# A change to a kernel

A Trainium2 kernel in Tile. Each change is traced through the code before it is run; then its result is given, and at the end why.

## The reference

~~~python
import jax, jax.numpy as jnp
from jax import lax
import numpy as np
D_MODEL = 1024
BATCH = 1
SEQ = 1024
DEPTH = 1
DEC_BATCH = 1
DEC_SEQ = 512
PAST_LEN = 128
HEAD_DIM = 64
DIL_PAIRS = ((128, 1), (512, 4), (2048, 16))
HEADS_PER_DIL = 4
N_ATTN_HEADS = HEADS_PER_DIL * len(DIL_PAIRS)
ATTN_WIDTH = N_ATTN_HEADS * HEAD_DIM
N_GMLP_GROUPS = 4
GMLP_GROUP_DIM = 64
GMLP_WIDTH = N_GMLP_GROUPS * GMLP_GROUP_DIM
GMLP_CHUNK = 128
MIX_WIDTH = ATTN_WIDTH + GMLP_WIDTH
IN_WIDTH = 3 * ATTN_WIDTH + 2 * GMLP_WIDTH
D_FF = ((-(-8 * D_MODEL // 3) + 255) // 256) * 256
N_MOD = 6
RMS_EPS = 1e-6
LN_EPS = 1e-5
NEG_INF = -1e30
kernel_name = "hybrid_dilated_attn_gmlp_encoder"
def rms_norm(x, g):
    x32 = x.astype(jnp.float32)
    y = x32 * lax.rsqrt(jnp.mean(x32 * x32, axis=-1, keepdims=True) + RMS_EPS)
    return (y * g.astype(jnp.float32)).astype(x.dtype)
def alibi_slopes():
    return 2.0 ** (-8.0 * jnp.arange(1, N_ATTN_HEADS + 1, dtype=jnp.float32) / N_ATTN_HEADS)
def dilated_window_attention(q, k, v, dil, n_side, slopes):
    B, S, H, E = q.shape
    L = S // dil
    nb = -(-L // n_side)
    Lp = nb * n_side
    def to_classes(t):
        return t.reshape(B, L, dil, H, E).transpose(0, 2, 1, 3, 4)
    qc, kc, vc = to_classes(q), to_classes(k), to_classes(v)
    qb = jnp.pad(qc, ((0, 0), (0, 0), (0, Lp - L), (0, 0), (0, 0))).reshape(B, dil, nb, n_side, H, E)
    def windows(t):
        tp = jnp.pad(t, ((0, 0), (0, 0), (n_side, Lp - L + n_side), (0, 0), (0, 0)))
        tp = tp.reshape(B, dil, nb + 2, n_side, H, E)
        return jnp.concatenate([tp[:, :, :-2], tp[:, :, 1:-1], tp[:, :, 2:]], axis=3)
    kw, vw = windows(kc), windows(vc)
    a = jnp.arange(n_side)
    c = jnp.arange(3 * n_side)
    blk = jnp.arange(nb)
    rel = c[None, :] - n_side - a[:, None]
    key_idx = blk[:, None] * n_side - n_side + c[None, :]
    valid = (jnp.abs(rel)[None] <= n_side) & ((key_idx >= 0) & (key_idx < L))[:, None, :]
    bias = -slopes[:, None, None] * (dil * jnp.abs(rel)).astype(jnp.float32)[None]
    s = jnp.einsum('bdnqhe,bdnkhe->bdnhqk', qb, kw, preferred_element_type=jnp.float32) * (E ** -0.5)
    s = jnp.where(valid[None, None, :, None], s + bias[None, None, None], NEG_INF)
    lse = jax.nn.logsumexp(s, axis=-1)
    p = jnp.exp(s - lse[..., None])
    o = jnp.einsum('bdnhqk,bdnkhe->bdnqhe', p.astype(v.dtype), vw)
    o = o.reshape(B, dil, Lp, H, E)[:, :, :L].transpose(0, 2, 1, 3, 4).reshape(B, S, H, E)
    lse = lse.transpose(0, 1, 2, 4, 3).reshape(B, dil, Lp, H)[:, :, :L].transpose(0, 2, 1, 3).reshape(B, S, H)
    return o, lse
def chunked_spatial_gating(u, v, w_s, b_s, ln_g):
    B, S, _ = u.shape
    u = jax.nn.gelu(u)
    v = jax.nn.gelu(v).reshape(B, S // GMLP_CHUNK, GMLP_CHUNK, N_GMLP_GROUPS, GMLP_GROUP_DIM)
    v32 = v.astype(jnp.float32)
    mu = jnp.mean(v32, axis=-1, keepdims=True)
    var = jnp.mean(jnp.square(v32 - mu), axis=-1, keepdims=True)
    vn = (v32 - mu) * lax.rsqrt(var + LN_EPS) * ln_g.astype(jnp.float32).reshape(N_GMLP_GROUPS, GMLP_GROUP_DIM)
    sv = jnp.einsum('gts,bnsgc->bntgc', w_s.astype(jnp.float32), vn) \
        + b_s.astype(jnp.float32).T[None, None, :, :, None]
    return u * sv.reshape(B, S, GMLP_WIDTH).astype(u.dtype)
def encoder_layer(x, c, w_ada, b_ada, g_pre_mix, w_in, w_s, b_s, g_gmlp, w_out,
                  g_post_mix, g_pre_ffn, w_gu, w_down, g_post_ffn):
    B, S, D = x.shape
    mod = (jnp.dot(jax.nn.silu(c), w_ada) + b_ada)[:, None, :]
    sh1, sc1, gt1, sh2, sc2, gt2 = jnp.split(mod, N_MOD, axis=-1)
    h = rms_norm(x, g_pre_mix) * (1.0 + sc1) + sh1
    proj = jnp.dot(h, w_in)
    A = ATTN_WIDTH
    q = proj[..., :A].reshape(B, S, N_ATTN_HEADS, HEAD_DIM)
    k = proj[..., A:2 * A].reshape(B, S, N_ATTN_HEADS, HEAD_DIM)
    v = proj[..., 2 * A:3 * A].reshape(B, S, N_ATTN_HEADS, HEAD_DIM)
    gu = proj[..., 3 * A:3 * A + GMLP_WIDTH]
    gv = proj[..., 3 * A + GMLP_WIDTH:]
    slopes = alibi_slopes()
    outs, lses = [], []
    for gi, (window, dil) in enumerate(DIL_PAIRS):
        hs = slice(gi * HEADS_PER_DIL, (gi + 1) * HEADS_PER_DIL)
        o, l = dilated_window_attention(q[:, :, hs], k[:, :, hs], v[:, :, hs], dil,
                                        window // (2 * dil), slopes[hs])
        outs.append(o)
        lses.append(l)
    wts = jax.nn.softmax(jnp.stack(lses, axis=0), axis=0)
    attn = jnp.concatenate([(wts[gi][..., None] * outs[gi]).astype(x.dtype) for gi in range(len(DIL_PAIRS))],
                           axis=2).reshape(B, S, ATTN_WIDTH)
    gm = chunked_spatial_gating(gu, gv, w_s, b_s, g_gmlp)
    mix = jnp.dot(jnp.concatenate([attn, gm], axis=-1), w_out)
    x = x + gt1 * rms_norm(mix, g_post_mix)
    h = rms_norm(x, g_pre_ffn) * (1.0 + sc2) + sh2
    gate, up = jnp.split(jnp.dot(h, w_gu), 2, axis=-1)
    f = jnp.dot(jax.nn.silu(gate) * up, w_down)
    return x + gt2 * rms_norm(f, g_post_ffn)
def setup_inputs(seed: int = 0) -> dict:
    key = jax.random.key(seed)
    ks = jax.random.split(key, 18)
    f32 = jnp.float32
    nrm = lambda k, shape, s: jax.random.normal(k, shape, f32) * s
    gain = lambda k, shape: 1.0 + 0.02 * jax.random.normal(k, shape, f32)
    return {
        "x_prompt": jax.random.normal(ks[0], (BATCH, SEQ, D_MODEL), f32),
        "x_sample": jax.random.normal(ks[1], (DEC_BATCH, DEC_SEQ, D_MODEL), f32),
        "c_prompt": jax.random.normal(ks[2], (BATCH, D_MODEL), f32),
        "c_sample": jax.random.normal(ks[3], (DEC_BATCH, D_MODEL), f32),
        "w_ada": nrm(ks[4], (DEPTH, D_MODEL, N_MOD * D_MODEL), 0.5 * D_MODEL ** -0.5),
        "b_ada": nrm(ks[5], (DEPTH, N_MOD * D_MODEL), 0.02),
        "g_pre_mix": gain(ks[6], (DEPTH, D_MODEL)),
        "w_in": nrm(ks[7], (DEPTH, D_MODEL, IN_WIDTH), D_MODEL ** -0.5),
        "w_s": nrm(ks[8], (DEPTH, N_GMLP_GROUPS, GMLP_CHUNK, GMLP_CHUNK), GMLP_CHUNK ** -0.5),
        "b_s": gain(ks[9], (DEPTH, N_GMLP_GROUPS, GMLP_CHUNK)),
        "g_gmlp": gain(ks[10], (DEPTH, GMLP_WIDTH)),
        "w_out": nrm(ks[11], (DEPTH, MIX_WIDTH, D_MODEL), MIX_WIDTH ** -0.5),
        "g_post_mix": gain(ks[12], (DEPTH, D_MODEL)),
        "g_pre_ffn": gain(ks[13], (DEPTH, D_MODEL)),
        "w_gu": nrm(ks[14], (DEPTH, D_MODEL, 2 * D_FF), D_MODEL ** -0.5),
        "w_down": nrm(ks[15], (DEPTH, D_FF, D_MODEL), D_FF ** -0.5),
        "g_post_ffn": gain(ks[16], (DEPTH, D_MODEL)),
    }
def reference(x_prompt, x_sample, c_prompt, c_sample, w_ada, b_ada, g_pre_mix, w_in, w_s, b_s,
              g_gmlp, w_out, g_post_mix, g_pre_ffn, w_gu, w_down, g_post_ffn):
    y_prompt, y_sample = x_prompt, x_sample
    for l in range(DEPTH):
        params = (w_ada[l], b_ada[l], g_pre_mix[l], w_in[l], w_s[l], b_s[l], g_gmlp[l], w_out[l],
                  g_post_mix[l], g_pre_ffn[l], w_gu[l], w_down[l], g_post_ffn[l])
        y_prompt = encoder_layer(y_prompt, c_prompt, *params)
        y_sample = encoder_layer(y_sample, c_sample, *params)
    return (y_prompt, y_sample)
_drawn_inputs = setup_inputs
def setup_inputs(seed=0):
    import zlib
    import numpy as np
    out = dict(_drawn_inputs(seed))
    spreads = {}
    factors = {'g_pre_mix': 6.865,
     'b_s': 30.847,
     'g_gmlp': 28.344,
     'g_post_mix': 8.0,
     'g_pre_ffn': 19.714,
     'g_post_ffn': 33.803}
    for name, (base, spread) in spreads.items():
        noise = np.random.default_rng([zlib.crc32(name.encode()), seed]).standard_normal(out[name].shape)
        drawn = base * np.exp(spread * noise) if base else spread * noise
        out[name] = __import__('jax').numpy.asarray(drawn.astype(out[name].dtype))
    for name, factor in factors.items():
        out[name] = (out[name] * factor).astype(out[name].dtype)
    return out
~~~

## The kernel

This version passes the check below. Parts that the changes do not touch are left out, as marked.

~~~python
import math
from contextlib import ExitStack
import numpy as np
import concourse.bass as bass
import concourse.tile as tile
from concourse import bass_isa, mybir
F32 = mybir.dt.float32
F32R = mybir.dt.float32r
AF = mybir.ActivationFunctionType
ALU = mybir.AluOpType
AX = mybir.AxisListType
PSUM = bass.MemoryType.PSUM
DRAM = bass.MemoryType.DRAM
RED = bass_isa.ReduceOp
D = 1024
KC = 8
NG = 3
TG = 512
DFF = 2816
NJ = DFF // 128
RMS_EPS = 1e-6
LN_EPS = 1e-5
NEG = -1e30
GELU_C = math.sqrt(2.0 / math.pi)
GELU_A = 0.044715
def alibi(h):
    return float(np.float32(2.0) ** (np.float32(-8.0) * np.float32(h + 1) / np.float32(12)))
def distance_tables():
    k = np.arange(128)[:, None]
    out = []
    w = np.arange(256)[None, :]
    d = np.abs(w - 64 - k)
    out.append(np.where(d <= 64, -d, NEG))
    n = np.arange(128)[None, :]
    d = np.abs(n - k)
    out.append(np.where((n - k) % 2 == 0, -8 * d, NEG))
    out.append(np.where((n - k) % 4 == 0, -4 * d, NEG))
    return np.concatenate([np.asarray(o, np.float32) for o in out], axis=1)
def v3(ap, w):
    return ap.rearrange("p (a b) -> p a b", b=w)
def weave(a, b):
    todo = [a, b]
    while todo:
        g = todo.pop(0)
        try:
            next(g)
        except StopIteration:
            continue
        todo.append(g)
        yield
class Group:
    def __init__(self, halves, st, c):
        self.halves = halves
        self.n = TG * len(halves)
        self.st = st
        self.nt = self.n // 128
        self.c = c
class Layer:
    def __init__(self, tc, ctx, a):
        self.tc = tc
        self.nc = tc.nc
        self.a = a
        self.P = Group([0, 1], 8, 0)
        self.S = Group([2], 4, 1)
        pool = lambda name, **kw: ctx.enter_context(tc.tile_pool(name=name, bufs=1, **kw))
        self.cp = pool("cp")
        self.sb = pool("sb")
        self.ps = pool("ps", space=PSUM)
        self.dr = pool("dr", space=DRAM)
        self.mix = self.dr.tile([NG, KC, 128, TG], F32, name="mix")
        self.rden = self.dr.tile([NG, 2, 128, TG], F32, name="rden")
        self.x1 = self.dr.tile([NG, 128, KC, TG], F32, name="x1")
        self.hid = self.dr.tile([2, NJ, 128, TG], F32, name="hid")
        self.ops = self.dr.tile([7, 4, 128, TG], F32, name="ops")
        self.h = {}
        self.rs2 = {}
        self.den = {}
        self.pending = []
        self.wlo = 0
        self.ready = {}
        self.ada_due = -RATE[3]
        self.back = []
        self.ada = iter(())
    BUFS = dict(wraw=4, whl=4, h=16, sc=6, sd=2, qk=6, v=3, st=2, vm=2, ta=3, tb=2, xc=3, acc=2, rs=2, rq=4, gs=2)
    def t(self, tag, shape, dt=F32):
        return self.sb.tile(shape, dt, tag=tag, name=tag, bufs=self.BUFS[tag])
    def t4(self, tag, dt=F32):
        return self.t(tag, [128, 1024], dt)
    def t2(self, tag, dt=F32):
        return self.t(tag, [128, 512], dt)
    PBUFS = dict(mm=4, st=2, pv=2)
    def p(self, tag):
        return self.ps.tile([128, 512], F32, tag="p" + tag, name="p" + tag, bufs=self.PBUFS[tag])
    def tick(self, n):
        if n < 0:
            self.flush()
        while n and self.back:
            if next(self.back[0], self) is self:
                self.back.pop(0)
            else:
                n -= 1
    def flush(self):
        todo, self.pending = self.pending, []
        with self.tc.high_priority(offset=1):
            for f in todo:
                f()
    def split(self, hi, lo, src, eng=None):
        self.nc.scalar.copy(hi, src)
        (eng or self.nc.vector).tensor_tensor(out=lo, in0=src, in1=hi.bitcast(F32), op=ALU.subtract)
    def weights(self, src, n=1024, share=0, tag="whl"):
        ws = []
        for o in range(0, n, 512):
            e = min(512, n - o)
            w = self.t(tag, [128, 2, 512], F32R)
            raw = self.t2("wraw")
            self.nc.sync.dma_start(out=raw[:, :e], in_=src[:, o:o + e])
            self.wlo = (self.wlo + share) % 4
            eng = self.nc.gpsimd if self.wlo < share else self.nc.vector
            self.split(w[:, 0, :e], w[:, 1, :e], raw[:, :e], eng)
            ws.append(w)
        return ws
    def mm(self, out, lhsT, rhs, start, stop=True):
        self.nc.tensor.matmul(out, lhsT, rhs, start=start, stop=stop, skip_group_check=True)
    def mm3(self, out, w, kcs, hs, first=True, last=True):
        n = len(kcs)
        assert len(hs) == n
        for i, (k, hk) in enumerate(zip(kcs, hs)):
            o = slice(128 * (k % 4), 128 * (k % 4) + 128)
            wh, wl = w[k // 4][:, 0, o], w[k // 4][:, 1, o]
            self.mm(out, wh, hk[:, 0], first and i == 0, False)
            self.mm(out, wh, hk[:, 1], False, False)
            self.mm(out, wl, hk[:, 0], False, last and i == n - 1)
    def square_sum(self, squares):
        nc = self.nc
        acc = self.t2("acc")
        for i, sq in enumerate(squares):
            if i == 0:
                sq(acc)
            else:
                t = self.t2("ta")
                sq(t)
                nc.vector.tensor_tensor(out=acc, in0=acc, in1=t, op=ALU.add)
        return acc
    def rms(self, ss, keep=True):
        with self.tc.high_priority(offset=1):
            return self.rms_now(ss, keep)
    def rms_now(self, ss, keep):
        nc = self.nc
        ss = ss if isinstance(ss, list) else [ss]
        n = ss[0].shape[-1] // 128
        ps = self.p("st")
        for j, s in enumerate(ss):
            for i in range(n):
                self.mm(ps[:, 2 * i:2 * i + 2], s[:, 128 * i:128 * i + 128], self.ones.broadcast_to((128, 2)),
                        i == 0 and j == 0, j == len(ss) - 1)
        y = self.t("rq", [128, 4])[:, :n]
        nc.vector.tensor_scalar(out=y, in0=ps[:, 0:2 * n:2], scalar1=1.0 / D, scalar2=RMS_EPS, op0=ALU.mult, op1=ALU.add)
        nc.gpsimd.tensor_tensor(out=y, in0=y, in1=self.half8[:, :n], op=ALU.pow)
        return self.spread(y, keep) if keep is not None else y
    def spread(self, y, keep):
        nc = self.nc
        n = y.shape[-1]
        dg = self.t2("tb")
        ps = self.p("st")
        for i in range(n):
            o = slice(128 * i, 128 * i + 128)
            nc.scalar.activation(dg[:, o], self.ident, AF.Copy, scale=y[:, i:i + 1])
            self.mm(ps[:, o], self.ones.broadcast_to((128, 128)), dg[:, o], i == 0)
        if not keep:
            return ps
        rs = self.t("rs", [128, 512])
        nc.scalar.copy(rs, ps)
        return rs
    def load_chunk(self, src, tag="xc"):
        x = self.t2(tag)
        self.nc.sync.dma_start(out=x, in_=src)
        return x
    def constants(self):
        nc, a, cp = self.nc, self.a, self.cp
        self.par = cp.tile([128, 96], F32, name="par")
        nc.sync.dma_start(out=self.par, in_=a["par"])
        self.cst = cp.tile([128, 642], F32, name="cst")
        nc.scalar.dma_start(out=self.cst[:, 0:128], in_=a["cst"][:, 0:128])
# ... lines 184 to 192 left out
        self.mod = cp.tile([128, 6, 8, 2], F32, name="mod")
        self.G = [cp.tile([128, 8, 2], F32, name=f"G{i}") for i in range(4)]
        self.ones = cp.tile([128, 1], F32, name="ones")
        nc.gpsimd.memset(self.ones, 1.0)
        self.ones64 = cp.tile([128, 64], F32, name="ones64")
        nc.gpsimd.memset(self.ones64, 1.0)
        self.half8 = cp.tile([128, 8], F32, name="half8")
        nc.gpsimd.memset(self.half8, -0.5)
        self.row = cp.tile([128, 264], F32, name="row")
        self.sil = cp.tile([128, 8, 2], F32, name="sil")
        th = cp.tile([128, 8, 2], F32, name="th")
        nc.scalar.activation(th, cT, AF.Tanh, scale=0.5)
        nc.vector.scalar_tensor_tensor(out=th, in0=th, scalar=1.0, in1=cT, op0=ALU.add, op1=ALU.mult)
        nc.vector.tensor_scalar(out=self.sil, in0=th, scalar1=0.5, scalar2=None, op0=ALU.mult)
        self.silz = cp.tile([128, 8, 32], F32, name="silz")
        nc.vector.memset(self.silz, 0.0)
        nc.vector.tensor_copy(self.silz[:, :, 0:2], self.sil)
    def gmlp_constants(self):
        wraw = self.t2("xc")
        self.nc.sync.dma_start(out=wraw, in_=self.a["ws"])
        self.wsp = self.t("qk", [128, 4, 2, 128], F32R)
        self.split(self.wsp[:, :, 0], self.wsp[:, :, 1], v3(wraw, 128))
    def finish_mod(self, m, ks):
        nc = self.nc
        for g in range(2):
            nc.vector.tensor_tensor(out=self.mod[:, m, ks, g], in0=self.mod[:, m, ks, g],
                                    in1=self.b_ada[:, m, ks], op=ALU.add)
            i, gain, one = {1: (0, 0, 1.0), 2: (1, 1, 0.0), 4: (2, 2, 1.0), 5: (3, 3, 0.0)}.get(m, (None,) * 3)
            if i is not None:
                nc.vector.scalar_tensor_tensor(out=self.G[i][:, ks, g], in0=self.mod[:, m, ks, g], scalar=one,
                                               in1=self.gains[gain][:, ks], op0=ALU.add, op1=ALU.mult)
    def turned(self, ps, n, tag="tb"):
        e = self.t2(tag)
        self.nc.scalar.copy(e, ps)
        for i in range(n):
            self.mm(ps[:, 2 * i:2 * i + 2], e[:, 128 * i:128 * i + 128], self.sel, i == 0)
        return ps[:, 0:2 * n]
    def ada_load(self, ch):
        ws = []
        for pc in range(4):
            tag = ("h", "h", "qk", "vm" if pc < 2 else "sd")[ch]
            w = v3(self.t(tag, [128, 1536 if tag == "sd" else 1024])[:, 0:1024], 512)
            self.nc.sync.dma_start(out=w, in_=self.a["wada1"][ch, pc])
            ws.append(w)
        return ws
# ... lines 238 to 276 left out
    def x_stats(self, load):
        nc = self.nc
        def sq(kc):
            def f(out):
                nc.scalar.activation(out, load(kc), AF.Square)
            return f
        return self.rms(self.square_sum([sq(kc) for kc in range(KC)]))
    def x_stats_behind(self, load, rs, gi):
        nc = self.nc
        acc = self.t2("acc")
        for kc in range(KC):
            x = load(kc)
            if kc == 0:
                nc.scalar.activation(acc, x, AF.Square)
            else:
                nc.scalar.activation(x, x, AF.Square)
                nc.vector.tensor_tensor(out=acc, in0=acc, in1=x, op=ALU.add)
            yield
        rs[gi] = self.rms(acc)
    def alongside(self, g):
        self.back.insert(0, weave(self.back.pop(0), g) if self.back else g)
    def modulate(self, load, rs, G, sh, c, hs, eng):
        nc = self.nc
        eng = [nc.gpsimd if e == 'P' else nc.vector for e in eng]
        for kc in range(KC):
            x = load(kc)
            t = self.t2("tb")
            nc.vector.tensor_tensor(out=t, in0=x, in1=rs, op=ALU.mult)
            h = self.t("h", [128, 2, 512], F32R)
            nc.scalar.activation(t, t, AF.Identity, bias=sh[:, kc, c:c + 1], scale=G[:, kc, c:c + 1])
            self.split(h[:, 0], h[:, 1], t, eng[kc % len(eng)])
            hs.append(h)
            yield
    def chunks(self, src):
        return lambda kc: self.load_chunk(src[:, kc])
    def resident_tiles(self, src, tags):
        ts = []
        for i, tag in enumerate(tags):
            t = self.t(tag, [128, 2, 512])
            self.nc.sync.dma_start(out=t, in_=src[:, 2 * i:2 * i + 2])
            ts.append(t)
        return ts
    def resident(self, src, tags):
        ts = self.resident_tiles(src, tags)
        return lambda kc: ts[kc // 2][:, kc % 2]
    def make_h(self, gi, rs, load, eng):
        self.h[gi] = []
        return self.modulate(load, rs, self.G[0], self.mod[:, 0], 0 if gi < 2 else 1, self.h[gi], eng)
    def project(self, grp, tiles, steps, between=None):
        ws = [self.ready.pop(ti, None) or self.weights(self.a["win"][ti], share=SHARE[grp.c]) for ti, _, _ in tiles]
        for hf, gi in enumerate(grp.halves):
# ... lines 328 to 346 left out
        ps = [self.p("mm") for _ in tiles]
        for kc in range(KC):
# ... lines 349 to 356 left out
        for p, (_, evac, after) in zip(ps, tiles):
# ... lines 358 to 363 left out
    def more_ada(self, n):
        self.ada_due += n
        while self.ada_due >= 1:
            self.ada_due -= 1
            next(self.ada, None)
    def classes(self, grp, g):
        return (1, 4, grp.st)[g]
    def by_class(self, grp, g, t):
        return t[:, :grp.n].rearrange("p (n c) -> p c n", c=self.classes(grp, g))
    def qk_tile(self, grp, sp, g, keep, what):
        nc = self.nc
        T = []
        def evac(hf, ps):
            if not T:
                T.append(self.t4("qk"))
                keep[what] = T[0]
            c = self.classes(grp, g)
            k = 512 // c
            dst = T[0][:, :grp.n].rearrange("p (c n) -> p c n", c=c)[:, :, k * hf:k * hf + k]
            src = ps.rearrange("p (n c) -> p c n", c=c)
            if what == "Q":
                nc.scalar.activation(dst, src, AF.Copy, scale=0.125)
            else:
                nc.vector.tensor_copy(dst, src)
        return evac
    def window(self, grp, T):
        lo, hi = 128 * T - 64, 128 * T + 192
        return max(lo, 0), min(hi, grp.n), lo
    def biased(self, out, table, slope, ps):
        self.nc.vector.scalar_tensor_tensor(out=out, in0=table, scalar=slope, in1=ps, op0=ALU.mult, op1=ALU.add)
    def scores(self, grp, sp, g, keep, sc):
        Q, K = keep["Q"], keep["K"]
        rows = [slice(0, 64), slice(64, 128)]
        slopes = [alibi(4 * g + 2 * sp + a) for a in range(2)]
        if g == 0:
# ... lines 399 to 401 left out
            for j in range(nt // 2):
                ps = [self.p("st") for _ in range(2)]
                for i in range(2):
                    T = 2 * j + i
# ... lines 406 to 433 left out
        else:
            if grp is self.P:
                for a in range(2):
                    sc[a][2] = self.t4("sc")
            elif g == 1:
                for a in range(2):
                    both = self.t4("sc")
                    sc[a][1], sc[a][2] = both[:, 0:512], both[:, 512:1024]
            if g == 2:
                tab, f = self.D2 if grp is self.P else self.D2s, 1.0
            else:
                tab, f = self.D0[:, 64:192], 4.0
            for b in range(grp.nt // 4):
                ps = [self.p("st") for _ in range(2)]
                for i in range(4):
                    c = 128 * (4 * b + i)
                    for a, r in enumerate(rows):
                        self.mm(ps[a][:, 128 * i:128 * i + 128], K[r, c:c + 128], Q[r, c:c + 128], i == 0)
                for a in range(2):
                    self.biased(v3(sc[a][g][:, 512 * b:512 * b + 512], 128),
                                tab[:, None, :].broadcast_to((128, 4, 128)), f * slopes[a], v3(ps[a], 128))
    def v_tile(self, grp, g, out):
        nc = self.nc
        vT = []
        def evac(hf, ps):
            if not vT:
                vT.append(self.t4("vm"))
            nc.scalar.copy(vT[0][:, 512 * hf:512 * hf + 512], ps)
        def tokens(i):
            if g == 0:
                return slice(128 * i, 128 * i + 128)
            if g == 1 and grp is self.P:
                o = 512 * (i % 2) + i // 2
                return slice(o, 512 * (i % 2) + 512, 4)
            return slice(i, grp.n, grp.st)
        def after():
            v = self.t4("v")
            out[g] = v
            for b in range(grp.nt // 4):
                ps = self.p("st")
                for i in range(4):
                    nc.tensor.transpose(ps[:, 128 * i:128 * i + 128], vT[0][:, tokens(4 * b + i)], self.ident)
                nc.scalar.copy(v[:, 512 * b:512 * b + 512], ps)
        return evac, after
    def reduce_keys(self, grp, sc, x):
        nc = self.nc
        tt = lambda o, i0, i1: nc.vector.tensor_tensor(out=o, in0=i0, in1=i1, op=ALU.max)
        n = grp.n
        s0 = sc[0]
        m = len(s0)
        vs = [t.rearrange("p (t h w) -> p t h w", h=2, w=128) for t in s0]
        nc.vector.tensor_copy(x[:, 0:64], s0[0][:, 64:128])
        nc.vector.tensor_copy(x[:, n - 64:n], s0[-1][:, 896:960])
        for i in range(m):
            o = 64 + 512 * i
            tt(v3(x[:, o:o + 384], 128), vs[i][:, 0:3, 1], vs[i][:, 1:4, 0])
            if i + 1 < m:
                tt(x[:, o + 384:o + 512], vs[i][:, 3, 1], vs[i + 1][:, 0, 0])
        yield
        x1, x2 = self.by_class(grp, 1, x), self.by_class(grp, 2, x)
        if grp is self.P:
            v = sc[1].rearrange("p (r b w) -> p r b w", r=4, b=2)
            for bk in range(2):
# ... lines 497 to 503 left out
    def minus_max(self, grp, sc, M):
        nc = self.nc
        def sub(o, m):
            nc.vector.tensor_tensor(out=o, in0=o, in1=m, op=ALU.subtract)
        n = grp.n
        s0 = sc[0]
        for i, t in enumerate(s0):
            v = t.rearrange("p (t h w) -> p t h w", h=2, w=128)
            q = 512 * i
# ... lines 513 to 515 left out
            else:
                sub(v[:, 0:4, 0], v3(M[:, q - 64:q + 448], 128))
            if i == len(s0) - 1:
                sub(v[:, 0:3, 1], v3(M[:, q + 64:q + 448], 128))
                sub(t[:, 896:960], M[:, n - 64:n])
            else:
                sub(v[:, 0:4, 1], v3(M[:, q + 64:q + 576], 128))
            e0, e1 = (64 if i == 0 else 0), (960 if i == len(s0) - 1 else 1024)
            nc.scalar.activation(t[:, e0:e1], t[:, e0:e1], AF.Exp)
            yield
        M1, M2 = self.by_class(grp, 1, M), self.by_class(grp, 2, M)
        if grp is self.P:
            v = sc[1].rearrange("p (r b w) -> p r b w", r=4, b=2)
            for bk in range(2):
                sub(v[:, :, bk], M1[:, :, 64 * bk:64 * bk + 192])
        else:
            sub(v3(sc[1], 128), M1)
        nc.scalar.activation(sc[1], sc[1], AF.Exp)
        yield
        sub(v3(sc[2], 128), M2)
        nc.scalar.activation(sc[2], sc[2], AF.Exp)
        yield
    def softmax(self, grp, sc):
        x = self.t4("st")
        yield from self.reduce_keys(grp, sc, x)
        self.nc.gpsimd.partition_all_reduce(x[:, :grp.n], x[:, :grp.n], channels=128, reduce_op=RED.max)
        yield
        yield from self.minus_max(grp, sc, x)
    def pieces(self, grp, g, b, sc):
        out = []
        if g == 0:
            for T in range(grp.nt):
                q0, q1, base = self.window(grp, T)
                a0, a1 = max(q0, 512 * b), min(q1, 512 * b + 512)
                if a0 < a1:
                    o = 256 * (T % 4) + a0 - base
                    out.append((T, a0, a1, [sc[a][0][T // 4][:, o:o + a1 - a0] for a in range(2)]))
        elif g == 1 and grp is self.P:
            for r in (2 * b, 2 * b + 1):
                for bk in range(2):
                    q0 = 256 * r + 64 * bk
                    o = 384 * r + 192 * bk
                    out.append((2 * r + bk, q0, q0 + 192, [sc[a][1][:, o:o + 192] for a in range(2)]))
        else:
            for i in range(4 * b, 4 * b + 4):
                o = 128 * i
                out.append((i, o, o + 128, [sc[a][g][:, o:o + 128] for a in range(2)]))
        return out
    def values(self, grp, sp, sc, vs, den):
        nc = self.nc
        for g in range(3):
            c = self.classes(grp, g)
            u = self.t4("vm")
            for b in range(grp.nt // 4):
                pn, pd = self.p("pv"), self.p("pv")
                for n, (i, q0, q1, ps) in enumerate(self.pieces(grp, g, b, sc)):
                    q = slice(q0 - 512 * b, q1 - 512 * b)
                    for out, lhs in ((pn, [vs[g][:, 128 * i + 64 * a:128 * i + 64 * a + 64] for a in range(2)]),
                                     (pd, [self.ones64] * 2)):
                        for a in range(2):
                            self.mm(out[64 * a:64 * a + 64, q], lhs[a], ps[a], n == 0)
                    yield
                k = c // (grp.nt // 4)
                def nat(t):
                    if g == 0:
                        return t[:, 512 * b:512 * b + 512]
                    return t[:, :grp.n].rearrange("p (n c) -> p c n", c=c)[:, k * b:k * b + k]
                seen = (lambda t: t) if g == 0 else (lambda t: t.rearrange("p (c n) -> p c n", c=k))
                with self.tc.high_priority(offset=1):
                    nc.scalar.copy(nat(u), seen(pn))
                    if g == 0:
                        nc.vector.tensor_copy(nat(den), pd)
                    else:
                        nc.vector.tensor_tensor(out=nat(den), in0=nat(den), in1=seen(pd), op=ALU.add)
            for hf, gi in enumerate(grp.halves):
                nc.sync.dma_start(out=self.mix[gi, 2 * g + sp], in_=u[:, 512 * hf:512 * hf + 512])
            yield
    def attention_slot(self, grp, sp, steps, between=None, start=None):
        sc = [{}, {}]
        vs = {}
        tiles = []
        for g in range(3):
            keep = {}
            evq, evk = (self.qk_tile(grp, sp, g, keep, w) for w in "QK")
            tiles.append((9 * sp + 3 * g, evq, lambda: None))
            tiles.append((9 * sp + 3 * g + 1, evk, lambda g=g, keep=keep: self.scores(grp, sp, g, keep, sc)))
        def behind():
            while len(vs) < 3:
                yield
            yield from weave(self.softmax(grp, sc[0]), self.softmax(grp, sc[1]))
            den = self.t4("st")
            yield from self.values(grp, sp, sc, vs, den)
            for hf, gi in enumerate(grp.halves):
                d = den[:, 512 * hf:512 * hf + 512]
                self.nc.vector.reciprocal(out=d, in_=d)
                if grp is self.P and sp:
                    self.den[gi] = d
                else:
                    self.nc.sync.dma_start(out=self.rden[gi, sp], in_=d)
                yield
        for g in range(3):
            evac, after = self.v_tile(grp, g, vs)
            tiles.append((9 * sp + 3 * g + 2, evac, after))
        if start:
            tiles = [tiles[i] for i in FIRST]
        tiles[-1] = tiles[-1][:2] + ((lambda f=tiles[-1][2]: (f(), self.back.append(behind()))),)
        tiles = [[t] for t in tiles]
        if start:
            first = self.project_first(grp, [t[0] for t in tiles[:4]], steps)
            start(first)
            for _ in first:
                pass
            tiles = tiles[4:]
        if between:
            tiles[:2] = [tiles[0] + tiles[1]]
        for t in tiles:
            self.project(grp, t, steps, between if t is tiles[0] else None)
    def gelu2(self, ps, tag):
        nc = self.nc
        t = self.t2(tag)
        nc.scalar.activation(t, ps, AF.Square)
        nc.scalar.activation(t, t, AF.Copy, bias=GELU_C, scale=GELU_A * GELU_C)
        nc.vector.tensor_tensor(out=t, in0=t, in1=ps, op=ALU.mult)
        nc.scalar.activation(t, t, AF.Tanh)
        nc.vector.scalar_tensor_tensor(out=t, in0=t, scalar=1.0, in1=ps, op0=ALU.add, op1=ALU.mult)
        return t
    def gmlp(self, gi, steps):
        nc = self.nc
        self.gmlp_constants()
        wv = [self.weights(self.a["wgv"][i], share=SHARE[2]) for i in range(2)]
        ws = []
        for b in range(2):
            ps = self.p("mm")
            for i in range(2):
                T = 2 * b + i
                for kc in range(KC):
                    hk = self.h[gi][kc][:, :, 128 * T:128 * T + 128]
                    wk = wv[kc // 4][kc % 4 // 2][:, :, 256 * (kc % 2):256 * (kc % 2) + 256]
                    o = ps[:, 256 * i:256 * i + 256]
                    self.mm(o, hk[:, 0], wk[:, 0], i == 0 and kc == 0)
                    self.mm(o, hk[:, 1], wk[:, 0], False)
                    self.mm(o, hk[:, 0], wk[:, 1], False)
# ... lines 658 to 661 left out
        for b in range(2):
            w = ws[b]
            w3 = v3(w, 64)
            st = self.t("gs", [128, 2, 8])
            nc.vector.tensor_reduce(out=st[:, 0], in_=w3, op=ALU.add, axis=AX.X)
            nc.vector.tensor_scalar(out=st[:, 0], in0=st[:, 0], scalar1=1.0 / 64, scalar2=None, op0=ALU.mult)
            bc = lambda t: t[:, :, None].broadcast_to((128, 8, 64))
            nc.vector.tensor_tensor(out=w3, in0=w3, in1=bc(st[:, 0]), op=ALU.subtract)
            sq = self.p("st")
            nc.scalar.activation(sq, w, AF.Square)
            nc.vector.tensor_reduce(out=st[:, 1], in_=v3(sq, 64), op=ALU.add, axis=AX.X)
            nc.vector.tensor_scalar(out=st[:, 1], in0=st[:, 1], scalar1=1.0 / 64, scalar2=4.0 * LN_EPS,
                                    op0=ALU.mult, op1=ALU.add)
            nc.gpsimd.tensor_tensor(out=st[:, 1], in0=st[:, 1], in1=self.half8, op=ALU.pow)
            nc.vector.tensor_tensor(out=w3, in0=w3, in1=bc(st[:, 1]), op=ALU.mult)
            vh = self.t("qk", [128, 8, 2, 64], F32R)
            self.split(vh[:, :, 0], vh[:, :, 1], w3)
            vhs.append(vh)
        us = []
        for j in range(2):
# ... lines 682 to 684 left out
            us.append(self.gelu2(ps, "acc"))
        cc = self.t("st", [128, 2, 512])
        for T in range(4):
            pv = self.p("st")
            for g in range(4):
                lhsT = vhs[T // 2][:, 4 * (T % 2) + g].rearrange("p a b -> p (a b)")
                for part in range(2):
                    self.mm(pv[:, 128 * g:128 * g + 128], lhsT, self.wsp[:, g, part], g == 0 and part == 0)
            t = self.t2("ta")
            nc.scalar.copy(t[0:64], pv[64:128])
            pq = pv.rearrange("p (j g t) -> p j g t", j=2, g=2)
            tq = t.rearrange("p (j g t) -> p j g t", j=2, g=2)
            for g2 in range(2):
                nc.vector.tensor_tensor(out=cc[64 * g2:64 * g2 + 64, :, 128 * T:128 * T + 128],
                                        in0=pq[0:64, :, g2], in1=tq[0:64, :, g2], op=ALU.add)
        for j in range(2):
            nc.vector.scalar_tensor_tensor(
                out=v3(cc[:, j], 128), in0=v3(cc[:, j], 128), scalar=self.row[:, 256 + j:257 + j],
                in1=self.row[:, None, 128 * j:128 * j + 128].broadcast_to((128, 4, 128)),
                op0=ALU.mult, op1=ALU.add)
            nc.vector.scalar_tensor_tensor(out=us[j], in0=cc[:, j], scalar=0.5, in1=us[j], op0=ALU.mult, op1=ALU.mult)
            nc.sync.dma_start(out=self.mix[gi, 6 + j], in_=us[j])
        self.tick(2 * steps)
    def post(self, gi, product, G, xsrc, dst, follow, steps):
        nc = self.nc
        c = 0 if gi < 2 else 1
        last = gi == 1 and not follow
        ys = []
        def sq(mt):
            def f(out):
                ps = product(mt)
                if mt % 2 == 0:
                    ys.append(self.t("sc", [128, 2, 512]))
                nc.scalar.activation(ys[-1][:, mt % 2], ps, AF.Copy, scale=G[:, mt, c:c + 1])
                nc.scalar.activation(out, ps, AF.Square)
                self.tick(steps)
            return f
        if last:
            self.post_last(sq, ys, product, G, xsrc, dst)
            return
        ss = self.square_sum([sq(mt) for mt in range(KC)])
        def fin(mt, rs):
            def f(out):
                y = ys[mt // 2][:, mt % 2]
                x = self.load_chunk(xsrc[:, mt])
                nc.vector.tensor_tensor(out=y, in0=y, in1=rs, op=ALU.mult)
                nc.vector.tensor_tensor(out=y, in0=y, in1=x, op=ALU.add)
                nc.sync.dma_start(out=dst[:, mt], in_=y)
                if follow:
                    nc.scalar.activation(x if out is None else out, y, AF.Square)
                return x
            return f
        def behind():
            rs = self.rms(ss)
            yield
            fs = [fin(mt, rs) for mt in range(KC)]
            if follow:
                t = self.t2("acc")
                for i, f in enumerate(fs):
                    if i == 0:
                        f(t)
                    else:
                        nc.vector.tensor_tensor(out=t, in0=t, in1=f(None), op=ALU.add)
                    yield
                self.rs2[gi] = self.rms(t, keep=None)
            else:
                for f in fs:
                    f(None)
                    yield
        self.back.append(behind())
    def post_last(self, sq, ys, product, G, xsrc, dst):
        nc = self.nc
        xs = self.resident_tiles(xsrc, ["h"] * 4)
        ss = self.square_sum([sq(mt) for mt in range(KC - 1)])
        for i, ps in enumerate(product(KC - 1, True)):
            o = slice(256 * i, 256 * i + 256)
            with self.tc.high_priority(offset=1):
                nc.scalar.activation(ys[-1][:, 1, o], ps, AF.Copy, scale=G[:, KC - 1, 0:1])
                t = self.t2("ta")[:, 0:256]
                nc.scalar.activation(t, ps, AF.Square)
                rs = self.rms([ss[:, o], t], keep=False)[:, None, 0:256].broadcast_to((128, 2, 256))
            for j in range(4):
                y = ys[j][:, :, o]
                nc.vector.tensor_tensor(out=y, in0=y, in1=rs, op=ALU.mult)
                eng = nc.gpsimd if j % 2 == 0 else nc.vector
                eng.tensor_tensor(out=y, in0=y, in1=xs[j][:, :, o], op=ALU.add)
                nc.sync.dma_start(out=dst[:, 2 * j:2 * j + 2, o], in_=y)
    def mix_in(self, gi, hs):
        r = {}
        for sp in range(1 if gi < 2 else 2):
            r[sp] = self.load_chunk(self.rden[gi, sp], "rs")
        for kc in self.mixed(gi):
            x = self.load_chunk(self.mix[gi, kc])
            if kc < 6:
                while kc % 2 not in r:
                    if gi in self.den:
                        r[1] = self.den[gi]
                    else:
                        yield
                self.nc.vector.tensor_tensor(out=x, in0=x, in1=r[kc % 2], op=ALU.mult)
            h = self.t("h", [128, 2, 512], F32R)
            self.split(h[:, 0], h[:, 1], x)
            hs.append(h)
            yield
    def mixed(self, gi):
        return range(KC) if gi == 2 else MIXED
    def out_proj(self, gi, hs, steps):
        def product(mt):
            w = self.weights(self.a["wout"][mt], share=SHARE[3])
            ps = self.p("mm")
            self.mm3(ps, w, self.mixed(gi), hs)
            self.flush()
            self.more_ada(RATE[2])
            return ps
        self.post(gi, product, self.G[1], self.a["x"][gi], self.x1[gi], True, steps)
    OPS = ["h"] * 8 + ["v"] * 3 + ["qk"] * 6 + ["vm"] * 2 + ["sc"] + ["h"] * 8
    HIDP = ["h"] * 8 + ["v"] * 3 + ["qk"] * 6 + ["vm"] * 2 + ["sc"] + ["st"] * 2
    def sub(self, out, a, b, eng=None):
        (eng or self.nc.vector).tensor_tensor(out=out, in0=a, in1=b, op=ALU.subtract)
    def operands(self):
        nc = self.nc
        rs = [self.spread(self.rs2[gi], True) for gi in range(2)]
        yield
        for k in range(4):
            a, b = self.t("sd", [128, 3, 512]), self.t("sd", [128, 3, 512])
            B = {(0, 0): a[:, 0], (0, 1): a[:, 1], (1, 0): a[:, 2], (1, 1): b[:, 0]}
            for (kk, gi), t in B.items():
                nc.sync.dma_start(out=t, in_=self.x1[gi, :, k + 4 * kk])
            yield
            for (kk, gi), t in B.items():
                kc = k + 4 * kk
                nc.vector.tensor_tensor(out=t, in0=t, in1=rs[gi], op=ALU.mult)
                nc.scalar.activation(t, t, AF.Identity, bias=self.mod[:, 3, kc, 0:1], scale=self.G[2][:, kc, 0:1])
                if gi:
                    yield
            B11, B12, B21, B22, T1, T2 = a[:, 0], a[:, 1], a[:, 2], b[:, 0], b[:, 1], b[:, 2]
            keep = lambda o, t: nc.sync.dma_start(out=self.ops[o, k], in_=t)
            self.sub(T1, B12, B11)
            self.sub(T2, B22, T1)
# ... lines 824 to 834 left out
    def operands_in(self, ops, first, last, wide):
        src = self.ops.rearrange("o k p t -> p (o k) t")
        i = first
        while i < last:
            if i < first + wide:
                n = min(3, first + wide - i)
                t = self.t("sd", [128, 3, 512])
                self.nc.sync.dma_start(out=t[:, :n], in_=src[:, i:i + n])
                xs = [t[:, j] for j in range(n)]
            else:
# ... lines 845 to 851 left out
    def wino_weights(self, raw, s3, tags):
        A11, A12, A21, A22 = raw
        n = 0
        def op(src):
            nonlocal n
            w = self.t(tags[n % 2], [128, 2, 512], F32R)
            n += 1
            self.split(w[:, 0], w[:, 1], src)
            return w
        yield op(A11)
        self.sub(s3, A11, A21)
        self.nc.vector.tensor_tensor(out=A21, in0=A21, in1=A22, op=ALU.add)
        self.sub(A11, A21, A11)
        yield op(A11)
# ... lines 866 to 871 left out
    def wino_products(self, w, ops, fresh):
        for o, (bank, first) in enumerate(((0, True), (1, True), (0, False), (1, False), (2, True), (1, False),
                                           (2, False))):
            if first:
                fresh[bank] = self.p("pv" if bank == 2 else "mm")
            wt = next(w)
            for k in range(4):
                c = slice(128 * k, 128 * k + 128)
                h = ops[o][k]
                ps = fresh[bank]
                self.mm(ps, wt[:, 0, c], h[:, 0], first and k == 0, False)
                self.mm(ps, wt[:, 0, c], h[:, 1], False, False)
                self.mm(ps, wt[:, 1, c], h[:, 0], False, k == 3)
            yield
    def ffn_up(self, ops):
        nc = self.nc
        add = lambda o, a, b: nc.vector.tensor_tensor(out=o, in0=a, in1=b, op=ALU.add)
        def silu(t, g):
            nc.scalar.activation(t, g, AF.Tanh, scale=0.5)
            nc.vector.scalar_tensor_tensor(out=t, in0=t, scalar=1.0, in1=g, op0=ALU.add, op1=ALU.mult)
        def gated(t, u, gi, j):
            nc.vector.scalar_tensor_tensor(out=t, in0=t, scalar=0.5, in1=u, op0=ALU.mult, op1=ALU.mult)
            nc.sync.dma_start(out=self.hid[gi, j], in_=t)
        for j in range(NJ):
            if j % 2 == 0:
                raw = [self.t2("wraw") for _ in range(4)]
                s3 = self.t2("ta")
            else:
                a, b = self.t("sd", [128, 3, 512]), self.t("sd", [128, 3, 512])
                raw, s3 = [a[:, 0], a[:, 1], a[:, 2], b[:, 0]], b[:, 1]
            for i in range(4):
                nc.sync.dma_start(out=raw[i], in_=self.a["wgu"][2 * j + i // 2, :, 512 * (i % 2):512 * (i % 2) + 512])
            ps = {}
            steps = self.wino_products(self.wino_weights(raw, s3, ("whl", "whl" if j < 7 else "sc")), ops, ps)
# ... lines 906 to 908 left out
            next(steps)
            e = self.t("st", [128, 2, 512])
            e6, e67 = e[:, 0], e[:, 1]
            add(e6, p1, ps[1])
# ... lines 913 to 927 left out
    def ffn_down(self, gi):
        hid = []
        for j in range(NJ):
            x = self.load_chunk(self.hid[gi, j])
            h = self.t(self.HIDP[j], [128, 2, 512], F32R)
            self.split(h[:, 0], h[:, 1], x)
            hid.append(h)
        self.down(gi, hid)
    HID = ["v"] * 3 + ["qk"] * 6 + ["st"] * 2 + ["vm"] * 2 + ["sc"] + ["h"] * 8
    def ffn_in(self, gi, hs):
        yield from self.modulate(self.chunks(self.x1[gi]), self.spread(self.rs2[gi], True), self.G[2], self.mod[:, 3],
                                 0 if gi < 2 else 1, hs, H3)
# ... lines 940 to 961 left out
    def down(self, gi, hid):
        def product(mt, halves=False):
            ps = self.p("mm")
            ws = []
            for k0 in range(0, NJ, 8):
                n = min(8, NJ - k0)
                w = self.weights(self.a["wdn"][mt, :, 128 * k0:128 * (k0 + n)], 128 * n, tag="h" if halves and k0 < 16 else "whl")
                ws.append((w, n, k0))
                if not halves:
                    self.mm3(ps, w, range(n), hid[k0:k0 + n], k0 == 0, k0 + n == NJ)
            return by_halves(ws, ps) if halves else ps
        def by_halves(ws, ps):
            for i in range(2):
                o = slice(256 * i, 256 * i + 256)
                ps = ps if i == 0 else self.p("mm")
                for w, n, k0 in ws:
                    self.mm3(ps[:, 0:256], w, range(n), [h[:, :, o] for h in hid[k0:k0 + n]], k0 == 0, k0 + n == NJ)
                yield ps[:, 0:256]
# ... lines 980 to 996 left out
        def prepare(gi):
            x = self.chunks(self.a["x"][gi])
            yield from self.x_stats_behind(x, rs, gi)
            yield from self.make_h(gi, rs[gi], x, H1)
        def start(first):
            def two(g):
                next(g, None)
                next(g, None)
# ... lines 1005 to 1015 left out
        def second_half():
            while len(self.h[1]) < KC:
                self.tick(1)
# ... lines 1019 to 1022 left out
        while 1 not in rs:
# ... lines 1024 to 1059 left out
SHARE = (0, 0, 0, 0)
RATE = (0.6, 0.2, 0.5, 1)
FIRST = (6, 7, 0, 1, 2, 3, 4, 5, 8)
FIRST_WIN = (2, 5, 0, 1)
STEPS = (3, 6, 3, 4)
MIXED = (6, 7, 0, 2, 4, 1, 3, 5)
# ... lines 1066 to 1069 left out
GS = 4
NT = 8
def lay_out(inp):
# ... lines 1073 to 1081 left out
    sel = np.tile(np.eye(32, 2, dtype=np.float32), (4, 1))
# ... lines 1083 to 1106 left out
def build(tc, a):
    with ExitStack() as ctx:
        Layer(tc, ctx, a).run()
def kernel(**inputs):
# ... lines 1111 to 1114 left out
    aps = {k: nc.dram_tensor("in_" + k, v.shape, mybir.dt.from_np(v.dtype), kind="ExternalInput").ap()
           for k, v in a.items()}
    aps["y"] = nc.dram_tensor("out_y", (NG, 128, KC, TG), F32, kind="ExternalOutput").ap()
# ... lines 1118 to 1123 left out
~~~

## The check

Each version is built for the chip and then run in the instruction-level simulator with its race detector on. The run must end, and the outputs must be finite and agree with the reference within bounds. A version can fail by a data race, a semaphore race, a deadlock, NaN or inf, wrong values, a read of memory that it has not written, or a refusal by the build. The simulator fills memory that was never written with NaN and refuses most reads of bytes that still belong to an earlier tile. Tile gives a tile its slot at its first write; tiles of one tag take their slots in the order in which the code first writes them, while other ready work may be reordered; a deadlock over slots is found when the kernel is built.

## Change 1, to the kernel above

~~~diff
--- before.py
+++ after.py
@@ -75,6 +75,7 @@
         self.h = {}
         self.rs2 = {}
         self.den = {}
+        self.stored = set()
         self.pending = []
         self.wlo = 0
         self.ready = {}
@@ -561,19 +562,35 @@
                 o = 128 * i
                 out.append((i, o, o + 128, [sc[a][g][:, o:o + 128] for a in range(2)]))
         return out
+    def den_pieces(self, grp, g, sc):
+        H, c = grp.n // 2, self.classes(grp, g)
+        m = H // c
+        out = [[], []]
+        for b in range(grp.nt // 4):
+            for i, q0, q1, ps in self.pieces(grp, g, b, sc):
+                r, n0, n1 = q0 // (2 * m), q0 % (2 * m), (q1 - 1) % (2 * m) + 1
+                for h in range(2):
+                    a0, a1 = max(n0, m * h), min(n1, m * h + m)
+                    if a0 < a1:
+                        o = r * m + a0 - m * h
+                        out[h].append((slice(o, o + a1 - a0), [p[:, a0 - n0:a1 - n0] for p in ps]))
+        for t in out:
+            t.sort(key=lambda e: (e[0].start // m, e[0].start - e[0].stop))
+        assert len(out[0]) == len(out[1])
+        return out
     def values(self, grp, sp, sc, vs, den):
         nc = self.nc
+        H = grp.n // 2
         for g in range(3):
             c = self.classes(grp, g)
             u = self.t4("vm")
             for b in range(grp.nt // 4):
-                pn, pd = self.p("pv"), self.p("pv")
+                pn = self.p("pv")
                 for n, (i, q0, q1, ps) in enumerate(self.pieces(grp, g, b, sc)):
                     q = slice(q0 - 512 * b, q1 - 512 * b)
-                    for out, lhs in ((pn, [vs[g][:, 128 * i + 64 * a:128 * i + 64 * a + 64] for a in range(2)]),
-                                     (pd, [self.ones64] * 2)):
-                        for a in range(2):
-                            self.mm(out[64 * a:64 * a + 64, q], lhs[a], ps[a], n == 0)
+                    for a in range(2):
+                        self.mm(pn[64 * a:64 * a + 64, q], vs[g][:, 128 * i + 64 * a:128 * i + 64 * a + 64], ps[a],
+                                n == 0)
                     yield
                 k = c // (grp.nt // 4)
                 def nat(t):
@@ -583,12 +600,23 @@
                 seen = (lambda t: t) if g == 0 else (lambda t: t.rearrange("p (c n) -> p c n", c=k))
                 with self.tc.high_priority(offset=1):
                     nc.scalar.copy(nat(u), seen(pn))
-                    if g == 0:
-                        nc.vector.tensor_copy(nat(den), pd)
-                    else:
-                        nc.vector.tensor_tensor(out=nat(den), in0=nat(den), in1=seen(pd), op=ALU.add)
+            pd = self.p("pv")
+            for n, quad in enumerate(zip(*self.den_pieces(grp, g, sc))):
+                for h, (q, ps) in enumerate(quad):
+                    for a in range(2):
+                        j = 64 * h + 32 * a
+                        self.mm(pd[j:j + 32, q], self.ones64[:, 0:32], ps[a], n == 0)
+                if n % 2:
+                    yield
+            with self.tc.high_priority(offset=1):
+                if g == 0:
+                    nc.vector.tensor_copy(den, pd[:, :H])
+                else:
+                    o = den.rearrange("p (n c) -> p c n", c=c)
+                    nc.vector.tensor_tensor(out=o, in0=o, in1=pd[:, :H].rearrange("p (c n) -> p c n", c=c), op=ALU.add)
             for hf, gi in enumerate(grp.halves):
                 nc.sync.dma_start(out=self.mix[gi, 2 * g + sp], in_=u[:, 512 * hf:512 * hf + 512])
+                self.stored.add((gi, 2 * g + sp))
             yield
     def attention_slot(self, grp, sp, steps, between=None, start=None):
         sc = [{}, {}]
@@ -603,15 +631,19 @@
             while len(vs) < 3:
                 yield
             yield from weave(self.softmax(grp, sc[0]), self.softmax(grp, sc[1]))
-            den = self.t4("st")
+            H = grp.n // 2
+            den = self.t4("st")[:, :H]
             yield from self.values(grp, sp, sc, vs, den)
-            for hf, gi in enumerate(grp.halves):
-                d = den[:, 512 * hf:512 * hf + 512]
-                self.nc.vector.reciprocal(out=d, in_=d)
-                if grp is self.P and sp:
-                    self.den[gi] = d
-                else:
-                    self.nc.sync.dma_start(out=self.rden[gi, sp], in_=d)
+            self.nc.vector.reciprocal(out=den, in_=den)
+            late = self.t("sd", [128, 3, 512]) if grp is self.P and sp else None
+            for h in range(2):
+                gi, o = (grp.halves[h], slice(0, 512)) if grp is self.P else (grp.halves[0], slice(H * h, H * h + H))
+                for j in range(4):
+                    i = 64 * h + 32 * (j // 2)
+                    dst = self.rden[gi, sp] if late is None else late[:, h]
+                    self.nc.sync.dma_start(out=dst[32 * j:32 * j + 32, o], in_=den[i:i + 32, :])
+                if late is not None:
+                    self.den[gi] = late[:, h]
                 yield
         for g in range(3):
             evac, after = self.v_tile(grp, g, vs)
@@ -774,6 +806,8 @@
         for sp in range(1 if gi < 2 else 2):
             r[sp] = self.load_chunk(self.rden[gi, sp], "rs")
         for kc in self.mixed(gi):
+            while kc < 6 and (gi, kc) not in self.stored:
+                yield
             x = self.load_chunk(self.mix[gi, kc])
             if kc < 6:
                 while kc % 2 not in r:
~~~

### Trace

1. The diff, hunk by hunk.
 - `self.stored` is a new Python set.
 - `den_pieces` splits the score pieces by token half.
 - `values` gives `pn` one "pv" bank per `b`. One `pd` bank per `g` follows, in four 32-row blocks of columns 0 to H-1, added into `den`.
 - `stored.add` marks each `mix` store traced in `values`.
 - In `behind`, `den` is `[128, H]` of tag "st". `late` is a new "sd" tile for P with sp=1. Eight DMAs expand `den` into `rden` or `late`.
 - `mix_in` yields until the `mix` chunk is stored.

2. Index arithmetic for P, g=0: n=1024, H=512, c=1, m=512.
 - `pieces` for b=0 gives T0 0–192, T1 64–320, T2 192–448, T3 320–512, T4 448–512.
 - For b=1 it gives T3 512–576, T4 512–704, T5 576–832, T6 704–960, T7 832–1024.
 - Each half gets five entries, and sorting by length gives 256, 256, 192, 192, 64 on both sides, so the assert holds and `zip` drops nothing.
 - Half 0 covers 0–512. Half 1 subtracts 512 and covers 0–512.

3. P, g=1: c=4, m=128, class length 256.
 - Piece (r, bk) has q0=256r+64bk, so n0=64bk. For bk=1, `(q1 - 1) % 256 + 1` is 256, not 0.
 - bk=0 (0–192) yields h0 0–128 and h1 128–192. bk=1 (64–256) yields h0 64–128 and h1 128–256.
 - Each half gets eight entries. The score slice for bk=1, h=1 is `p[:, 64:192]`, inside its 192 columns.
 - P, g=2: m=64, pieces 128i to 128i+128, slices 0:64 and 64:128, eight entries per half. All columns are covered.

4. S: n=512, H=256.
 - g=0 has m=256. h0 gets 0–192, 64–256, 192–256. h1 gets 256–320, 256–448, 320–512, which become 0–64, 0–192, 64–256. Three each, covering 0–256.
 - g=1 and g=2 have c=4 and m=64, with four entries each.
 - No column of `pd[:, :H]` stays unwritten for either group.

5. Does `n == 0` in four places of one bank clear a neighbour's partial sum? The outputs are `pd[j:j + 32, q]` with j = 0, 32, 64, 96. The Trainium skill's PSUM page limits a first matmul's clear to the bank times the 32-partition quadrants written. Each j is one quadrant and gets exactly one start. Later pieces overwrite columns whose bit is clear and add where it is set, even when one piece straddles both kinds. The sums are right.

6. Legality of that matmul: `ones64[:, 0:32]` is K=128, M=32, fp32, on a written constant. `ps` has K=128 and at most 256 columns. The output starts at 0/32/64/96, the column tile positions that the Trainium skill's TensorE page allows. All are on one row tile, so different row tiles never write one bank.

7. Bank rotation, tag "pv", two buffers.
 - P: `pn` b=0 takes bank A, `pn` b=1 bank B, and `pd` bank A after `scalar.copy(nat(u), seen(pn))` of b=0.
 - The next g takes B, A, B. No producer depends on a later user of its bank, and every bank has one evacuation. No slot cycle follows.

8. Combination into `den`. `pd` column is r*m + (n - m*h), and the natural column in the half is n'*c + r. `den.rearrange("p (n c) -> p c n")` against `pd[:, :H].rearrange("p (c n) -> p c n")` matches these. The vector add has one PSUM input and one SBUF input. g=0 writes all 128 rows and H columns before g=1 reads. The reciprocal works in place on fully written bytes.

9. Expansion. `i = 64 * h + 32 * (j // 2)`: j=0,1 copy head 0's 32 rows to rows 0–63, and j=2,3 copy head 1's to 64–127. That is the layout of `pn[64 * a:64 * a + 64]`, so of `mix`. P writes 512 columns for `halves[h]`. S writes columns 0–256 and 256–512 of `rden[2, sp]`. Shapes are 32×512 and 32×256 on both sides. SBUF partitions are stepped only through dim 0.

10. Does `late` collide with live "sd" data? P's `sc[1].rearrange("p (r b w) -> p r b w", r=4, b=2)` spans 1536 columns, the size of `[128, 3, 512]`; its allocation is left out. If "sd" holds both heads' tables, `late` takes one after its last reader, which is the g=1 `pn` and `pd` work traced earlier. Nothing in that work waits for `late`. Planes 0 and 1 are filled before `self.den[gi]` is published; plane 2 is never read.

11. Can a later "sd" user deadlock on `late`? S puts its g=1 and g=2 scores in "sc". `operands` takes two "sd" tiles per k, but begins with `self.rs2[gi]` for both halves, which follows `out_proj` of each, hence every read of `late` in `mix_in`. Those reads need only the chunk, `late` and an "h" slot. `ada_load` uses "sd" for channel 3, pieces 2 and 3; its callers are left out. Its visible work is a load that the reads of `late` do not need, so no cycle shows.

12. Could a read of `mix` be traced before its store? The new gate precedes `load_chunk(self.mix[gi, kc])`, and `stored.add` follows the DMA call. Order 6, 7, 0, 2, 4, 1, 3, 5 gates six chunks; 6 and 7 come from gmlp and are not gated, as before. A yield can spin only if nobody advances `behind`. For chunks 1, 3 and 5 the later wait for `self.den[gi]` needs the same `behind` to advance further, so there the gate adds no new wait target. For gi=2, `rden` is loaded on entry, which already presupposes both slots finished.

13. Step counts: P gains 2+4+4 yields per slot, so `behind` ends later against fixed ticks. Is `rden[gi, 0]` still traced before `mix_in` reads it? `self.back` advances from its head and `behind()` is appended, which keeps order unless `alongside` weaves across it. That scheduling in `run` is left out. The added gate and the den wait cover sp=1. Nothing printed shows an early read for sp=0.

14. Space: no new tag, no larger tile, PSUM still 4+2+2 banks. P's sp=1 denominator no longer holds an "st" slot until `mix_in` reads it.

15. Weighing. The riskiest new access is `late` in a rotating "sd" slot, closed by publishing `self.den[gi]` after its DMAs and by `operands` starting from both `rs2` entries. The four-quadrant accumulation closes in step 5. The remaining exposure is the unseen tick schedule. The forecast is that the version passes.

Verdict before the run: it passes the check (chance of passing: 84 in 100).

### Result

The version passed the check. It also gave the right result on a Trainium2 chip.

## Why change 1 passed

A near version produced NaN or inf:

~~~text
NonfiniteError: mix_66 has 65536 nan elements, 100%
~~~

From that version to this one:

~~~diff
--- before.py
+++ after.py
@@ -76,4 +76,5 @@
         self.rs2 = {}
         self.den = {}
+        self.stored = set()
         self.pending = []
         self.wlo = 0
@@ -616,4 +617,5 @@
             for hf, gi in enumerate(grp.halves):
                 nc.sync.dma_start(out=self.mix[gi, 2 * g + sp], in_=u[:, 512 * hf:512 * hf + 512])
+                self.stored.add((gi, 2 * g + sp))
             yield
     def attention_slot(self, grp, sp, steps, between=None, start=None):
@@ -805,4 +807,6 @@
             r[sp] = self.load_chunk(self.rden[gi, sp], "rs")
         for kc in self.mixed(gi):
+            while kc < 6 and (gi, kc) not in self.stored:
+                yield
             x = self.load_chunk(self.mix[gi, kc])
             if kc < 6:
~~~

A load of a `mix` chunk could most easily have been traced before its store. In `MIXED` order chunk 1 (g=0, sp=1) is the first odd chunk below 6. `x = self.load_chunk(self.mix[gi, kc])` stands above the loop that waits for `self.den[gi]`, so that wait protects chunks 3 and 5 but not 1. Chunks 0, 2 and 4 are stored before the same slot writes `rden[gi, 0]`, which is loaded on entry with no gate even in the passing version.

What closes it is `while kc < 6 and (gi, kc) not in self.stored: yield`, with `self.stored.add((gi, 2 * g + sp))` directly after the store is traced. Tile can order a read only after a write already traced.

The near version lacks only these lines and the set, and reports 65536 NaN elements, 100%: the size of one 128 by 512 chunk, not yet written when it was read. The message names neither chunk nor half; chunk 1 of a P half is likely. By the code, the denominator passes add 2+4+4 = 10 yields per P slot, which delays the stores; of the sp=1 slot's own ten, only the first 2 stand before the store of chunk 1. The parent had no gate; its slot with fewer yields likely stored chunk 1 in time, since the tick schedule in `run` is not printed.

The deciding rule is trace order, from the code; the NaN fill is the check's.

The trace in hindsight. The forecast was right. Step 12 decided it: it placed the gate before the load and the `add` after the store. It did not say that chunk 1 alone among the sp=1 chunks lacks the den wait, and step 15 ranked `late` as riskier than this read.

The recount gives five, eight and eight entries per half for P, 1536 "sd" columns and 10 added yields.

Steps 10, 11 and 13 leaned on left-out allocation, `ada_load` callers and the tick schedule. The pass settles for the check that no slot cycle arises and that `rden[gi, 0]` is stored before it is read; the chip run gave the right result too.

To carry over. When a change adds yields to a generator whose stores another generator reads back from DRAM, check for each chunk that a wait on the traced store stands above the load; a wait on a later result placed below the load does not protect the first chunk.
